# A change to a kernel

A Trainium2 kernel in raw Bass. Each change is traced through the code before it is run; then its result is given, and at the end why.

## The inputs

From the reference program:

~~~python
D_MODEL = 1024
BATCH = 1
SEQ = 256
DEPTH = 2
D_CONV = D_MODEL // 2
D_POOL = D_MODEL // 2
CONV_K = 31
POOL_WINDOWS = (2, 4, 8, 16)
N_POOL_GROUPS = len(POOL_WINDOWS)
POOL_GROUP = D_POOL // N_POOL_GROUPS
POOL_OUT_GROUP = D_MODEL // N_POOL_GROUPS
N_BRANCHES = 2
D_IN = 2 * D_CONV + D_POOL + N_BRANCHES * D_MODEL
N_EXPERT_GROUPS = 4
EXPERTS_PER_GROUP = 8
N_EXPERTS = N_EXPERT_GROUPS * EXPERTS_PER_GROUP
TOP_K = 2
D_EXPERT = D_MODEL // 4
N_MOD = 6
EPS = 1e-6
HEAD_DIM = 64
DIFF_HEADS = 4
DIFF_VDIM = 2 * HEAD_DIM
SB_HEADS = 8
DIFF_WIDTH = DIFF_HEADS * DIFF_VDIM
SB_WIDTH = SB_HEADS * HEAD_DIM
MIX_WIDTH = DIFF_WIDTH + SB_WIDTH
DIFF_QK = DIFF_HEADS * 2 * HEAD_DIM
SB_QK = SB_HEADS * HEAD_DIM
IN_WIDTH = 2 * DIFF_QK + DIFF_WIDTH + 2 * SB_QK + SB_WIDTH
Q_BLOCK = 128
PEER_HEADS = 8
N_KEYS = 128
N_EXPERTS_2 = N_KEYS * N_KEYS
PEER_TOPK = 16
HALF_Q = 128
QUERY_DIM = 2 * HALF_Q
TOKEN_CHUNK = 128
DEEPNORM_ALPHA = (2.0 * DEPTH) ** 0.25
LN_EPS = 1e-5
def setup_inputs(seed=0):
    out = dict(first_inputs(seed))
    for name, value in second_inputs(seed + 1).items():
        if name != "x":
            out[name + "_2"] = value
    return out
def setup_inputs(seed=0):
    import zlib
    import numpy as np
    out = dict(_drawn_inputs(seed))
    spreads = {}
    factors = {'conv_b': 3.312,
     'conv_ln_g': 2.701,
     'conv_ln_b': 4.582,
     'b_conv_out': 3.813,
     'b_router_group': 4.485,
     'b_router_expert': 4.693,
     'subln_g_2': 5.442}
    for name, (base, spread) in spreads.items():
        noise = np.random.default_rng([zlib.crc32(name.encode()), seed]).standard_normal(out[name].shape)
        drawn = base * np.exp(spread * noise) if base else spread * noise
        out[name] = __import__('jax').numpy.asarray(drawn.astype(out[name].dtype))
    for name, factor in factors.items():
        out[name] = (out[name] * factor).astype(out[name].dtype)
    return out
~~~

## The kernel

This version passes the check below. Parts that the changes do not touch are left out, as marked.

~~~python
import math
from contextlib import ExitStack
import concourse.bass as bass
import numpy as np
from concourse import mybir
F32 = mybir.dt.float32
BF16 = mybir.dt.bfloat16
F32R = mybir.dt.float32r
U32 = mybir.dt.uint32
I32 = mybir.dt.int32
ALU = mybir.AluOpType
ACT = mybir.ActivationFunctionType
AX = mybir.AxisListType
P = 128
D = 1024
T = 256
L = 2
KC = D // P
TH = T // P
CK = 31
DCONV = 512
CC = DCONV // P
# ... lines 23 to 34 left out
SLOTS = 3
TILE = 2048
HALF = TILE // 2
IN_T, POOL_T, CONV_T, OUT_T = 14, 1, 2, 4
J_IN = 0
J_POOL = J_IN + IN_T
# ... lines 41 to 47 stand in the diff
J_WO = IN2_T
J_WQ = J_WO + WO_T
J_KEY = J_WQ + WQ_T
J_U = J_KEY + KEY_T
J_V = J_U + U_T
# ... lines 53 to 58 stand in the diff
assert MOE_HOME + MOE_RING + MOE_X == MOE_SLOTS
WINDOWS = 2 * T + P
BLOCKS = [((3, 0, 128),),
# ... lines 62 to 92 left out
    at, out = 0, []
# ... lines 94 to 138 left out
ADA_SLOTS = 4
# ... lines 140 to 155 left out
LB = 3
UN_POOL, UN_CONV, UN_OUT, UN_ROUT = 14, 18, 22, 26
UNITS1 = 27
UN_WO, UN_WQ, UN_SC, UN_U = 12, 16, 24, 32
# ... lines 160 to 165 left out
    at, out = 0, {}
# ... lines 167 to 176 left out
def program(nc, w_ada, wstream, w_moe, x_in, params1, params2, consts, inv_count, out):
    ctx = ExitStack()
    with ctx:
        def sb(name, shape, dt=F32):
            return ctx.enter_context(nc.sbuf_tensor(name, shape, dt))
        def sem(name):
            return ctx.enter_context(nc.semaphore(name))
# ... lines 184 to 207 left out
        REGION = nc.sbuf_usable_end // 32 * 32 - 4 * 2 * KC * T
# ... lines 209 to 215 left out
        ada_home = nc.alloc_sbuf_tensor_at("ada_home", [P, 2, TILE], F32, offset=REGION)
        x_hi, x_lo = x_parts[:, 0], x_parts[:, 1]
# ... lines 218 to 221 left out
            return t[:, a:b]
        def area(at, n):
            return arena[:, at:at + n, :]
# ... lines 225 to 231 stand in the diff
        MEAN, RSTD = area(16, 1), area(18, 1)
        GA, GB = area(24, 8), area(32, 8)
        YA, YB = area(40, 8), area(48, 8)
        MIX, TMP1 = YA, GA
        VPAD = flat(64, 5)[:, 0:CC * (T + CK - 1)].rearrange("p (c t) -> p c t", c=CC)
        UP, CV = area(69, 4), area(73, 4)
        PPAD = [flat(77 + 5 * i, 5)[:, 0:CC * (T + 16)].rearrange("p (c t) -> p c t", c=CC) for i in range(4)]
        PLD = area(97, 4)
        CVN, CVS = area(116, 4), area(120, 4)
# ... lines 241 to 298 left out
        lin = [ctx.enter_context(nc.psum_tensor(f"lin{i}", [P, 512], F32))[:, :] for i in range(LB - 1)]
# ... lines 300 to 306 left out
        slot_free = [sem(f"slot_free{i}") for i in range(SLOTS)]
# ... lines 308 to 311 left out
        half_done = sem("half_done")
        first_loaded = [sem(f"first_loaded{k}") for k in range(KC // 2)]
        ada_loaded = [sem(f"ada_loaded{i}") for i in range(ADA_SLOTS)]
        ada_free = [sem(f"ada_free{i}") for i in range(ADA_SLOTS)]
# ... lines 316 to 327 left out
        lin_free = sem("lin_free")
# ... lines 329 to 332 left out
        pooled_ready, mixed_ready = sem("pooled_ready"), sem("mixed_ready")
# ... lines 334 to 349 left out
        x_hi_ready, x_lo_ready = sem("x_hi_ready"), sem("x_lo_ready")
# ... lines 351 to 373 left out
        def ada_groups_of(l):
            first, last = ada_range(l)
# ... lines 376 to 378 left out
        def _(sp):
# ... lines 380 to 382 left out
            def ada_tile(n):
                s = n % ADA_SLOTS
                sp.wait_ge(ada_free[s], n // ADA_SLOTS + 1)
                sp.dma_start(ada_slot[s], w_ada[KC + n]).then_inc(ada_loaded[s], 16)
            def block1_tile(l, j):
                s = j % SLOTS
                turn = l * (TILES1 // SLOTS) + j // SLOTS
                sp.wait_ge(slot_free[s], turn + 1)
                sp.dma_start(slot[s][:, :], wstream[turn * SLOTS + s]).then_inc(w_loaded[s], 16)
            def stream(first, n):
                with sp.Fori(0, n) as i:
                    for s in range(SLOTS):
                        sp.wait_ge(slot_free[s], first + i + 1)
                        sp.dma_start(slot[s][:, :], wstream[(first + i) * SLOTS + s]).then_inc(w_loaded[s], 16)
            def expert_tile(l, i, at):
# ... lines 398 to 401 left out
                elif i < MOE_SLOTS and s >= MOE_HOME:
                    sp.wait_ge(slot_free[s - MOE_HOME], (l + 1) * (TILES1 // SLOTS) + 1)
                sp.dma_start(moe_slot[s], w_moe[at]).then_inc(moe_loaded[s], 16)
            for l in range(L):
                first, last = ada_range(l)
# ... lines 407 to 419 left out
                for s in range(ADA_SLOTS):
                    sp.wait_ge(ada_free[s], last // ADA_SLOTS + 1)
                sp.wait_ge(mixed_ready, l + 1)
# ... lines 423 to 430 left out
            sp.wait_ge(slot_free[0], TILES // SLOTS + 1)
# ... lines 432 to 481 left out
        def _(pe):
# ... lines 483 to 497 left out
                    last.then_inc(stat_out, 1)
            def linear(count, j, rhs, unit, base_unit, chunks=None):
# ... lines 500 to 511 stand in the diff
                pe.sem_inc(slot_free[s], 1)
            for s in range(MOE_SLOTS):
# ... lines 514 to 520 stand in the diff
            pe.wait_ge(wide_ready, 1)
            zero_row = zeros[:, 0:1].to_broadcast([P, 512])
            def keep_going(bank, n):
                for _ in range(n):
                    mm(bank, zeros[:, :], zero_row, start=True, stop=True)
# ... lines 526 to 528 left out
            def half_tile(rings, c, j0, pairs, outs, closed, x_low=None, x_first=False, x_high=None, close=None):
                pe.wait_ge(hi_ready, pairs * 2 + c + 1)
                hi, lo = w_hi[c % 2], w_lo[c % 2]
                def add(out_, w, x, start, stop):
                    a, b = (x, w) if x_first else (w, x)
                    return mm(out_, a, b, start=start, stop=stop)
                for out_, terms in outs:
                    for i, (cols_, x) in enumerate(terms):
                        if x_high is not None and i % 2 == 0:
                            pe.wait_ge(x_high[0], x_high[1] + (i // 2 + 1))
                        add(out_, hi[:, cols_], x[0], start=(closed and i == 0), stop=False)
                if x_low is not None:
                    pe.wait_ge(*x_low)
                for out_, terms in outs:
                    for cols_, x in terms:
                        last = add(out_, hi[:, cols_], x[1], start=False, stop=False)
                last.then_inc(hi_used, 1)
                if c % 2 == 0:
                    pe.wait_ge(split_ready, pairs + c // 2 + 2)
                else:
                    j = j0 + c // 2
                    pe.wait_ge(slot_free[j % SLOTS], rings + j // SLOTS + 2)
                for out_, terms in outs:
                    for i, (cols_, x) in enumerate(terms):
                        last = add(out_, lo[:, cols_], x[0], start=False, stop=(closed and i == len(terms) - 1))
                    if close is not None:
                        if out_ is outs[-1][0]:
                            last.then_inc(half_done, 1)
                        mm(out_, zeros[:, :], zero_row, start=False, stop=True).then_inc(close, 1)
                if close is None:
                    last.then_inc(half_done, 1)
            def gather_bank(k):
                return acc[:, k % 7, :] if k % 7 < 4 else lin[k % 7 - 4]
            def whole_x(k):
                return slice(k * P, (k + 1) * P), (x_hi[:, k, :], x_lo[:, k, :])
# ... lines 564 to 577 left out
            def ada_tiles(first, last):
                for n in range(first, last):
                    s, k = n % ADA_SLOTS, n % KC
                    pe.wait_ge(ada_loaded[s], (n // ADA_SLOTS + 1) * 16)
                    ada_part(n // KC + 1, k, ada_slot[s], False).then_inc(ada_free[s], 1)
                    if k == KC - 1:
                        mm(ADA_SUM[:, :], zeros[:, :], zero_row, start=False, stop=True).then_inc(ada_summed, 1)
            for k in range(KC):
                if k % 2 == 0:
                    pe.wait_ge(first_loaded[k // 2], 32)
# ... lines 588 to 593 stand in the diff
                rings = l * (TILES1 // SLOTS)
                units = l * UNITS1
# ... lines 596 to 603 stand in the diff
                    ada_tiles(at, min(at + ADA_STEP, ada_range(l)[1]))
                    if j == MEAN_AT:
                        column_sum(l * 2 + 1, CV, CC)
                    elif j == VAR_AT:
                        column_sum(l * 2 + 2, SQ, CC)
                pe.wait_ge(pooled_ready, l + 1)
                w = loaded(rings, J_POOL)
                for g in range(CC):
                    pe.wait_ge(lin_free, units + UN_POOL + g + 1)
                    bank = lin[(UN_POOL + g) % LB]
# ... lines 614 to 616 left out
                    last.then_inc(slot_free[J_POOL % SLOTS] if g == CC - 1 else part_done, 1)
                pe.wait_ge(cvs_ready, l + 1)
                for j in range(CONV_T):
                    w = loaded(rings, J_CONV + j)[:, :].rearrange("p (k n) -> p k n", k=CC)
                    for half in range(2):
                        u = UN_CONV + 2 * j + half
                        pe.wait_ge(lin_free, units + u + 1)
                        for n in range(2):
                            for k in range(CC):
                                m = (2 * half + n) * P
# ... lines 627 to 635 stand in the diff
                keep_going(acc[:, 0, :], 13)
                pe.wait_ge(lin_free, units + UN_ROUT + 1)
                rw = par(par1, COL1, "router_w").rearrange("p (k n) -> p k n", k=KC)
                logits, no_rows = lin[UN_ROUT % LB][:, 0:TH * NR], zeros[:, 0:1].to_broadcast([P, TH * NR])
                mm(logits, zeros[:, :], no_rows, start=True, stop=False)
                for k in range(KC):
                    pe.wait_ge(h_ready, l * 2 * KC + (KC + k + 1))
                    for th in range(TH):
                        mm(logits[:, th * NR:(th + 1) * NR], H[:, k, th * P:(th + 1) * P], rw[:, k, :],
# ... lines 645 to 663 left out
                pe.wait_ge(lin_free, units + UNITS1 + LB)
# ... lines 665 to 687 left out
                def gate_up(p):
                    pe.wait_ge(act_ready, l * MOE_BLOCKS + p)
                    final = len(BLOCKS[p]) - 1
# ... lines 691 to 712 left out
                def down(p, read=None):
                    pe.wait_ge(act_t_ready, l * MOE_BLOCKS + p + 1)
                    pe.wait_ge(y_lo_ready, l * Y_PARTS + p)
                    final = len(BLOCKS[p]) - 1
# ... lines 717 to 755 left out
            norm_sum(2 * L, range(KC))
            keep_going(acc[:, 0, :], 13)
            with pe.Fori(0, L) as l:
# ... lines 759 to 772 stand in the diff
                        if v >= 1:
                            pe.wait_ge(lin_free, units + (QK_T + v + LB))
                        mm(bank[:, :], zeros[:, :], zero_row, start=True, stop=False)
                    outs = [(bank[:, th * T:(th + 1) * T],
                             [(slice(k * T, (k + 1) * T),
                               [x_parts[:, q, 4 * a + k, th * P:(th + 1) * P] for q in range(2)])
                              for k in range(KC // 2)]) for th in range(TH)]
                    half_tile(rings, 2 * (QK_T + v) + a, 0, pairs, outs, False, x_first=True)
                    if a == 1:
                        mm(bank[:, :], zeros[:, :], zero_row, start=False, stop=True).then_inc(values_done, 1)
                pe.wait_ge(alpha_made, 1)
                for j in range(QK_T):
                    pe.wait_ge(lin_free, units + j + 1)
# ... lines 786 to 797 left out
                def sb_scores(hh):
                    if hh >= 2:
                        pe.wait_ge(zs_ready, l * SH + hh - 1)
                    bank, r, c = sb_bank[hh % 2], sb_rows(hh), hh // 2
                    mm(bank[:, 0:T], SKT[r, c, 0:P], SQT[r, c, :], start=True, stop=True)
                    mm(bank[:, T:SW], SKT[r, c, P:T], SQT[r, c, P:T], start=True, stop=True).then_inc(z_done, 1)
                def sb_sums(hh):
# ... lines 805 to 807 left out
                    bank = sb_bank[hh % 2]
                    mm(bank[:, 0:T], later[:, :], LS[:, hh, 0:T], start=True, stop=False)
                    mm(bank[:, P:T], ones[:, :], LS[:, hh, T:SW], start=False, stop=True)
                    mm(bank[:, T:SW], later[:, :], LS[:, hh, T:SW], start=True, stop=True).then_inc(sums_done, 1)
# ... lines 812 to 821 left out
                pe.wait_ge(lin_free, units + QK_T + LB)
# ... lines 823 to 842 left out
                pe.wait_ge(lin_free, units + IN2_T + LB)
# ... lines 844 to 891 left out
                for t in range(J_WQ, J_WQ + WQ_T):
                    pe.wait_ge(lin_free, units + t + 1)
                    split_linear(t, l * 2 + 1 if t == J_WQ else None)
                pe.wait_ge(lin_free, units + UN_SC + LB)
                w = loaded(rings, J_KEY)[:, :].rearrange("p (s n) -> p s n", s=HP)
                for s in range(8):
                    th, q = divmod(s, 4)
                    pe.wait_ge(lin_free, units + UN_SC + s + 1)
# ... lines 900 to 903 left out
                    last.then_inc(slot_free[J_KEY % SLOTS] if s == 7 else part_done, 1)
# ... lines 905 to 908 left out
                with pe.Fori(0, HEAD) as i:
                    for s in range(SLOTS):
                        pe.wait_ge(lin_free, units + i * SLOTS + (UN_U + s + 1))
# ... lines 912 to 928 left out
                for c in range(C_TAIL, 2 * U_T):
                    if c % 2 == 0:
                        pe.wait_ge(lin_free, units + (UN_U + c // 2 + 1))
# ... lines 932 to 949 left out
        def _(act):
            A = nc.scalar.activation
            def gather_bank(k):
# ... lines 953 to 959 stand in the diff
                act.wait_ge(hi_used, number + c + 1)
# ... lines 961 to 967 stand in the diff
                    if final is not None:
                        act.wait_ge(gated, final)
                    last = A(act_hi[c % 2].unsqueeze(1), arena[:, bass.ds(arena_col, 1), :], ACT.Copy)
                last.then_inc(hi_ready, 1)
            def halves_done(number):
                act.wait_ge(half_done, number + 2)
            def unit1(l, u):
# ... lines 975 to 980 stand in the diff
                    tile_through(l * (TILES1 // SLOTS), J_POOL)
                elif u < UN_OUT:
                    tile_through(l * (TILES1 // SLOTS), J_CONV + (u - UN_CONV) // 2)
                else:
                    tile_through(l * (TILES1 // SLOTS), J_OUT + u - UN_OUT)
                return lin[u % LB]
            def unit2(l, u):
                count = l * (TILES2 // SLOTS) + L * (TILES1 // SLOTS)
# ... lines 989 to 995 stand in the diff
            def root(value, n):
                act.wait_ge(stat_out, value)
# ... lines 998 to 1011 left out
            act.sem_inc(lin_free, LB)
            act.wait_ge(small_loaded, 16)
            A(c_act[:, :], par(cst, COLC, "c"), ACT.Silu).then_inc(c_ready, 1)
            def ada_rows_out(group):
                act.wait_ge(ada_summed, group + 1)
                act.wait_ge(ada_turned, group)
                A(ADA_ROWS, ADA_SUM, ACT.Copy).then_inc(ada_rows, 1)
            def ada_mods_out(group):
                act.wait_ge(ada_turned, group + 1)
                A(mods[:, group * ADA_COLS:(group + 1) * ADA_COLS].rearrange("p (g c) -> p g c", g=4),
                  ADA_TURNED.rearrange("p (c g r) -> p g c r", c=4, g=4)[:, :, :, 0], ACT.Copy).then_inc(mods_ready, 1)
# ... lines 1023 to 1025 left out
            root(1, D)
            ada_rows_out(0)
            ada_mods_out(0)
# ... lines 1029 to 1038 stand in the diff
                        ada_mods_out(at // KC)
                    if (at + ADA_STEP) % KC == 0 and at + ADA_STEP <= ada_range(l)[1]:
                        ada_rows_out((at + ADA_STEP) // KC)
                    if j == VAR_AT:
# ... lines 1043 to 1049 left out
                for j in range(4):
                    bank = unit1(l, UN_POOL + j)
                    for n in range(2):
                        last = A(YB[:, 2 * j + n], bank[:, n * T:(n + 1) * T], ACT.Identity,
                                 scale=ps[:, 2 * j + n:2 * j + n + 1])
                    last.then_inc(lin_free, 1)
                bo = par(par1, COL1, "b_out")
                for j in range(4):
                    bank = unit1(l, UN_CONV + j)
                    for n in range(2):
# ... lines 1060 to 1067 stand in the diff
                    square(2 * j + 1)
                root(l * 4 + 4, D)
                modulated(1, l * 2 * KC + KC, l * 2 + 2)
                for i, b in enumerate((0, 2, 1, 3)):
                    act.wait_ge(tok_turned, l * 2 + i // 2 + 1)
                    A(XTOK[0][:, b * 512:(b + 1) * 512], acc[:, b, :], ACT.Copy).then_inc(tok_hi, 1)
                act.wait_ge(rl_ready, l + 1)
                A(RT[:, 200:210], RT[:, 200:210], ACT.Exp).then_inc(re_ready, 1)
                for k in range(KC):
                    act.wait_ge(gathered, l * KC + k + 1)
                    A(XS[:, k, 0:2 * T], gather_bank(k), ACT.Copy).then_inc(gather_out, 1)
                act.wait_ge(attr_done, l + 1)
                A(XA[:, 0:2 * T], stat[0:AT_N, :], ACT.Copy).then_inc(attr_out, 1)
# ... lines 1081 to 1094 left out
                for p in range(MOE_BLOCKS):
# ... lines 1096 to 1101 left out
                    act.wait_ge(y_done, l * Y_PARTS + p)
                    act.wait_ge(spread_ready, l * MOE_BLOCKS + p)
                    A(BACK, TURNED[:, 0:2 * P + 4], ACT.Copy).then_inc(act_t_ready, 1)
# ... lines 1105 to 1116 stand in the diff
                if k % 2 == 1:
                    last.then_inc(x_hi_ready, 1)
            for k in range(KC):
                A(xT[:, k, :], H[:, k], ACT.Copy).then_inc(x_chunks, 1)
# ... lines 1121 to 1127 stand in the diff
                    which, half = divmod(j, 2)
                    A((DQ, DK, SQT, SKT)[which][:, 2 * half:2 * half + 2],
                      unit2(l, j)[:, :].rearrange("p (c t) -> p c t", c=2), ACT.Copy).then_inc(lin_free, 1)
                def values_out(v):
                    act.wait_ge(values_done, l * len(VALUE_TILES) + (v + 1))
                    which, half = divmod(v, 2)
                    A((DV, SV)[which][:, :, half * T:(half + 1) * T],
                      lin[1][:, :].rearrange("p (c t) -> p c t", c=2), ACT.Copy).then_inc(lin_free, 1)
                act.wait_ge(lam_in, l + 1)
                A(lamb[:, 2:4], lamb[:, 0:2], ACT.Exp).then_inc(lam_exp, 1)
                def ln_normalized(n, name_g, name_b):
# ... lines 1139 to 1145 left out
                    for k in range(KC):
# ... lines 1147 to 1151 left out
                        elif n == 0:
                            last.then_inc(lin_free, 1)
# ... lines 1154 to 1161 left out
                def move(d):
                    b, h = divmod(d, DH)
                    act.wait_ge(tr_done, l * 8 + d + 1)
                    A(ATT_T[:, h, 0:b + 1, b * P:(b + 1) * P],
                      lin[0][:, 0:(b + 1) * P].rearrange("p (k q) -> p k q", k=b + 1),
                      ACT.Copy).then_inc(tr_out, 1)
# ... lines 1168 to 1206 left out
                for w4 in range(2):
                    act.wait_ge(spv_done, l * 2 + w4 + 1)
                    A(x_hi[:, 4 + 2 * w4:6 + 2 * w4], sb_bank[w4][:, :].rearrange("p (c t) -> p c t", c=2),
                      ACT.Copy).then_inc(spv_hi, 1)
# ... lines 1211 to 1213 left out
                for j in range(WQ_T):
                    if j < WQ_T - 1:
                        high_part(rings, 2 * (J_WQ + j) + 2, 0, pairs)
                        high_part(rings, 2 * (J_WQ + j) + 3, 0, pairs)
                    else:
                        high_part(rings, 0, J_U, pairs + LIN2_T)
                    A(QT[:, 2 * j:2 * j + 2], unit2(l, UN_WQ + j)[:, :].rearrange("p (c t) -> p c t", c=2),
                      ACT.Copy).then_inc(lin_free, 1)
                for s in range(8):
                    th, q = divmod(s, 4)
# ... lines 1224 to 1230 stand in the diff
                      lin[(UN_U + j) % LB][:, :].rearrange("p (c t) -> p c t", c=2), ACT.Gelu).then_inc(lin_free, 1)
                def u_steps(i):
                    for s in range(SLOTS):
                        high_part(rings + i, 2 * s + 1, J_U, pairs + i * 3)
                        high_part(rings + i, 2 * s + 2, J_U, pairs + i * 3)
# ... lines 1236 to 1248 left out
                A(gatesT, acc[:, 3, 0:T], ACT.Copy).then_inc(ptr_out, 1)
                def gelu_parts(t):
                    done = tokens_gated(t)
                    bank = lin[(UN_U + t) % LB][:, :].rearrange("p (c t) -> p c t", c=2)
# ... lines 1253 to 1284 left out
        def _(dve):
            V = nc.vector
            TT, TS, STT = V.tensor_tensor, V.tensor_scalar, V.scalar_tensor_tensor
# ... lines 1288 to 1296 left out
            def squares(src, dst):
                for c in halves_of(dst):
                    TT(dst[:, c], src[:, c], src[:, c], ALU.mult).then_inc(stat_in, 1)
            def scaled():
                for k in range(KC):
                    TT(H[:, k], xT[:, k], RSTD[:, 0], ALU.mult).then_inc(scaled_x, 1)
            def low_part(c, j, number, arena_col=None):
                dve.wait_ge(hi_ready, number + c + 1)
                if arena_col is not None:
                    TT(act_lo[c % 2].unsqueeze(1), arena[:, bass.ds(arena_col, 1), :], act_hi[c % 2].bitcast(F32).unsqueeze(1),
                       ALU.subtract).then_inc(act_lo_ready, 1)
                dve.wait_ge(half_done, number + c + 1)
                TT(w_lo[c % 2][:, :], slot[j % SLOTS][:, (c % 2) * HALF:(c % 2 + 1) * HALF], w_hi[c % 2][:, :].bitcast(F32),
                   ALU.subtract).then_inc(slot_free[j % SLOTS] if c % 2 else split_ready, 1)
# ... lines 1311 to 1318 left out
            for l in range(L):
                units = l * UNITS1
                def moved(u):
                    dve.wait_ge(lin_free, units + u + 1 + LB)
                rstd(l * 3 + 1)
                scaled()
                def modulation(layer, a, b, q, name, groups):
                    bias = par(par1, COL1, "b_ada")
                    dve.wait_ge(mods_ready, groups)
                    TT(mod[:, a:b], mods[:, layer * 6 * KC + a:layer * 6 * KC + b], bias[:, a:b], ALU.add)
                    dve.drain()
                    s = (3 * q + 1) * KC
                    STT(gain[:, q * KC:(q + 1) * KC], mod[:, s:s + KC], 1.0, par(par1, COL1, name), ALU.add, ALU.mult)
                    dve.drain().then_inc(mod_made, 1)
                if l == 0:
# ... lines 1334 to 1344 stand in the diff
                    moved(2 * half + 1)
                    TT(VPAD[:, cs, CK - 1:], UA[:, cs], SG[:, cs], ALU.mult)
                    dve.drain()
                    for c in both:
# ... lines 1349 to 1364 stand in the diff
                dve.drain()
                for s in range(4):
                    w = 1 << s
                    src = PPAD[s]
                    c = slice(s, CC)
# ... lines 1370 to 1406 stand in the diff
                    n = int(np.prod(shape))
                    v = RT[:, a:a + n]
# ... lines 1409 to 1430 left out
                TT(lge, logits[:, :, NG:NR], rb[:, :, NG:NR], ALU.add).then_inc(lin_free, 1)
# ... lines 1432 to 1469 left out
                TT(flats[2], flats[0], flats[1], ALU.add).then_inc(onehot_ready, 1)
# ... lines 1471 to 1481 left out
                place, number = RT2[:, 644:676], RT2[:, 676:708]
# ... lines 1483 to 1577 left out
                def y_low(p):
                    dve.wait_ge(y_hi_ready, l * Y_PARTS + p + 1)
                    if p < MOE_BLOCKS - 1:
                        STT(Y_LO[:, :], duo[:, :, :].rearrange("p b n -> p (b n)"), slot_w[:, p % 2:p % 2 + 1],
                            Y_HI[:, :].bitcast(F32), ALU.mult, ALU.subtract).then_inc(y_lo_ready, 1)
                    else:
                        for n in range(2):
                            c = slice(n * 512, (n + 1) * 512)
                            dve.wait_ge(y_hi_ready, l * Y_PARTS + p + 1 + n)
                            STT(Y_LO[:, c], duo[:, n, :], slot_w[:, p % 2:p % 2 + 1], Y_HI[:, c].bitcast(F32),
                                ALU.mult, ALU.subtract).then_inc(y_lo_ready, 1)
# ... lines 1589 to 1607 left out
                else:
                    TS(ALPHA_I, ident[:, :], ALPHA, None, ALU.mult)
                    TT(later[:, :], later[:, :], ident[:, :], ALU.add)
                    V.memset(EPS_COL, EPS2)
                    dve.drain().then_inc(alpha_made, 1)
                for n in range(KC):
                    if n % 2 == 0:
                        dve.wait_ge(moe_done, l * 4 + n // 2 + 1)
# ... lines 1616 to 1629 stand in the diff
            def ln_statistics(done, root_value):
                for b in range(4):
# ... lines 1632 to 1637 left out
                TS(LN_STD, LN_MV[:, :, 1], EPS2, None, ALU.add).then_inc(var_ready, 1)
# ... lines 1639 to 1643 left out
                for b in range(2):
                    TS(ZN[:, 0, b * 512:(b + 1) * 512], acc[:, b, :], LN_SCALE[:, 0:1], LN_SHIFT[:, 0:1],
                       ALU.mult, ALU.add).then_inc(near_ready, 1)
            def ln_split(done):
# ... lines 1648 to 1650 left out
                for j in range(4):
                    c = slice(2 * j, 2 * j + 2)
                    dve.wait_ge(x_chunks, done + (KC + j + 1))
                    V.tensor_copy(x_hi[:, c, :], xT[:, c, :]).then_inc(x_hi_ready, 1)
# ... lines 1655 to 1658 left out
            with dve.Fori(0, L) as l:
                units = l * UNITS2 + BASE2
                stat0 = l * 4 + (L * 4 + 1)
# ... lines 1662 to 1668 stand in the diff
                lq = par(par2, COL2, "lam_q")
                TT(LAM_PRODUCTS, lq, par(par2, COL2, "lam_k"), ALU.mult)
                dve.drain()
                V.tensor_reduce(lamb[:, 0:2], LAM_PRODUCTS.rearrange("p (q n) -> p q n", q=2), AX.X, ALU.add)\
                    .then_inc(lam_in, 1)
                dve.wait_ge(lam_exp, l + 1)
                TT(lamb[:, 4:5], lamb[:, 3:4], lamb[:, 2:3], ALU.subtract)
# ... lines 1676 to 1692 left out
                def combined(d):
# ... lines 1694 to 1704 left out
                    STT(ATT[d % 2][:, 0, 0:kv], EXO[d % 2][:, 1, 0:kv], rsm[:, a + 3:a + 4],
                        EXO[d % 2][:, 0, 0:kv], ALU.mult, ALU.add).then_inc(att_ready, 1)
                def sb_scaled(hh):
                    dve.wait_ge(z_done, l * SH + hh + 1)
                    STT(ZS[:, hh], sb_bank[hh % 2][:, 0:SW], HD ** -0.5, MASKED, ALU.mult, ALU.add).then_inc(zs_ready, 1)
                def sb_softplus(q):
                    pair = slice(2 * q, 2 * q + 2)
                    dve.wait_ge(l1_ready, l * (SH // 2) + (q + 1))
                    STT(LS[:, pair], ZS[:, pair], 0.0, LS[:, pair], ALU.max, ALU.add).then_inc(sp_ready, 1)
                def sb_exponents(q):
                    for hh in (2 * q, 2 * q + 1):
                        dve.wait_ge(sums_done, l * SH + hh + 1)
                        TT(WW[:, hh], ZS[:, hh], sb_bank[hh % 2][:, 0:SW], ALU.subtract).then_inc(wl_ready, 1)
# ... lines 1718 to 1738 left out
                V.tensor_copy(x_hi[:, 0:4, :], MIXT[:, 0:4]).then_inc(mixt_hi, 1)
                dve.drain()
                TT(x_lo[:, 0:4, :], MIXT[:, 0:4], x_hi[:, 0:4, :].bitcast(F32), ALU.subtract).then_inc(mixt_split, 1)
                for w4 in range(2):
                    dve.wait_ge(spv_hi, l * 2 + w4 + 1)
                    c = slice(4 + 2 * w4, 6 + 2 * w4)
                    last = TT(x_lo[:, c, :], sb_bank[w4][:, :].rearrange("p (c t) -> p c t", c=2),
                              x_hi[:, c, :].bitcast(F32), ALU.subtract)
                last.then_inc(mixt_split, 1)
                for c in range(2 * J_WO + 1, 2 * J_WQ + 2):
                    low_part(c, c // 2, number)
                ln_statistics(l * 8, root0 + 1)
# ... lines 1751 to 1757 stand in the diff
                        if s % step == step - 1:
                            yield
                    dve.drain()
# ... lines 1761 to 1848 left out
                def gated_columns(t):
# ... lines 1850 to 1852 left out
                    if done > 0:
                        a = arena[:, 2 * t:2 * t + 2, 0:done]
                        bank = lin[(UN_U + t) % LB][:, :].rearrange("p (c t) -> p c t", c=2)
                        TT(a, a, bank[:, :, 0:done], ALU.mult).then_inc(lin_free, 1)
                    else:
                        dve.sem_inc(lin_free, 1)
# ... lines 1859 to 1880 left out
                ln_split(l * 8 + 4).then_inc(x_lo_ready, 1)
                dve.drain().then_inc(layer_end2, 1)
            dve.drain().then_inc(final_ready, 1)
def kernel(**inputs):
# ... lines 1885 to 1892 left out
    def k_tiles(w, order=None):
        n = w.shape[1] // 256
        t = w.reshape(-1, P, n, 256).transpose(2, 1, 0, 3).reshape(n, P, -1)
        return t if order is None else t[order]
    stream = np.zeros((TILES, P, TILE), f32)
    at = 0
    def put(t):
        nonlocal at
        stream[at:at + t.shape[0], :, 0:t.shape[2]] = t
        at += t.shape[0]
# ... lines 1903 to 1912 stand in the diff
        put(f["w_o_2"][l].reshape(WO_T, 2, P, D).transpose(0, 2, 1, 3).reshape(WO_T, P, -1))
        put(halved(k_tiles(f["w_query_2"][l])))
        put(f["sub_keys_2"][l].transpose(3, 0, 1, 2).reshape(1, P, -1))
        u = f["expert_u_2"][l].reshape(P, U_T, 2, KC, P)
        put(u.transpose(1, 4, 2, 3, 0).reshape(U_T, P, -1))
        v = f["expert_v_2"][l].reshape(P, U_T, 2 * D)
        put(v.transpose(1, 0, 2))
# ... lines 1920 to 1956 left out
~~~

## The check

Each version is built for the chip and then run in the instruction-level simulator with its race detector on. The run must end, and the outputs must be finite and agree with the reference within bounds. A version can fail by a data race, a semaphore race, a deadlock, NaN or inf, wrong values, a read of memory that it has not written, or a refusal by the build. The simulator fills memory that was never written with NaN and refuses most reads of bytes that still belong to an earlier tile.

## Change 1, to the kernel above

~~~diff
--- before.py
+++ after.py
@@ -41,7 +41,7 @@
 J_CONV = J_POOL + POOL_T
 J_OUT = J_CONV + CONV_T
 TILES1 = J_OUT + OUT_T
-MEAN_AT, VAR_AT = 10, 12
+MEAN_AT, VAR_AT = 11, 12
 IN2_T, WO_T, WQ_T, KEY_T, U_T = 12, 4, 8, 1, NK // 2
 QK_T = 8
 VALUE_TILES = range(QK_T, IN2_T)
@@ -53,6 +53,13 @@
 TILES2 = J_V + U_T
 TILES = L * (TILES1 + TILES2)
 LIN2_T = IN2_T + WO_T + WQ_T
+THREE = (1, 3, 5, 7, 9, 11, 12, 13)
+PAIR_OF = {j: m for m, j in enumerate(THREE + tuple(range(J_OUT, J_OUT + OUT_T)))}
+PAIRS1 = len(PAIR_OF)
+PAIR_BASE2 = L * PAIRS1
+X_BASE2 = 2 * L
+LOWS_AT = {(0, 0): [(3, 0)], (0, 1): [(3, 1)], (0, 6): [(5, 0)], (0, 7): [(5, 1)], (0, 14): [(7, 0)],
+           (1, 0): [(7, 1)], (1, 5): [(9, 0)], (1, 6): [(9, 1)], (1, 12): [(11, 0)], (1, 13): [(11, 1)]}
 PAIRS2 = LIN2_T + 2 * U_T
 MOE_SLOTS = 13
 MOE_HOME, MOE_RING, MOE_X = 9, 2, 2
@@ -225,7 +232,7 @@
         def flat(at, n):
             return arena[:, at:at + n, :].rearrange("p a b -> p (a b)")
         FIRST_ADA = [flat(at, 8) for at in (24, 32, 40, 48, 64, 72, 80, 88)]
-        ada_slot = [ada_home[:, i, :] for i in range(2)] + [flat(56, 8), flat(101, 8)]
+        ada_slot = [flat(at, 8) for at in (40, 48, 56, 101)]
         ADA_ROWS = flat(109, 2)
         SQ, H = area(0, 8), area(8, 8)
         UA, SG = area(16, 4), area(20, 4)
@@ -500,12 +507,12 @@
                 w = loaded(count, j)
                 pe.wait_ge(lin_free, base_unit + unit + 1)
                 bank = lin[unit % LB]
-                wv = w[:, :].rearrange("p (k n) -> p k n", k=KC)
+                wv = w[:, :].rearrange("p (n k m) -> p n k m", n=2, k=KC)
                 for n in range(2):
                     for k in range(KC):
                         if n == 0 and chunks is not None:
                             pe.wait_ge(h_ready, chunks + k + 1)
-                        last = mm(bank[:, n * T:(n + 1) * T], wv[:, k, n * P:(n + 1) * P], rhs[:, k, :],
+                        last = mm(bank[:, n * T:(n + 1) * T], wv[:, n, k, :], rhs[:, k, :],
                                   start=(k == 0), stop=(k == KC - 1))
                 last.then_inc(slot_free[j % SLOTS], 1)
             for s in range(SLOTS):
@@ -514,7 +521,7 @@
                 pe.sem_inc(moe_free[s], 1)
             pe.sem_inc(half_done, 2)
             pe.sem_inc(hi_used, 2)
-            for s in range(ADA_SLOTS):
+            for s in range(2, ADA_SLOTS):
                 pe.sem_inc(ada_free[s], 1)
             pe.wait_ge(consts_made, 1)
             pe.wait_ge(zeros_made, 1)
@@ -588,6 +595,8 @@
                 if k == 4:
                     norm_sum(0, range(KC))
                 last = ada_part(0, k, FIRST_ADA[k], True)
+                if k in (2, 3):
+                    last.then_inc(ada_free[k - 2], 1)
             last.then_inc(ada_summed, 1)
             ada_turn(0)
             for l in range(L):
@@ -596,8 +605,19 @@
                 if l >= 1:
                     norm_sum(2 * l, range(KC))
                     keep_going(acc[:, 0, :], 13)
+                def three_pass(j, unit, event=None):
+                    pe.wait_ge(lin_free, units + unit + 1)
+                    for n in range(2):
+                        first = n == 0 and event is not None
+                        half_tile(rings, n, j, l * PAIRS1 + PAIR_OF[j],
+                                  [(lin[unit % LB][:, n * T:(n + 1) * T], [whole_x(k) for k in range(KC)])], True,
+                                  (x_lo_ready, event + 1) if first else None,
+                                  x_high=(x_hi_ready, event * (KC // 2)) if first else None)
                 for j in range(IN_T):
-                    linear(rings, J_IN + j, H, j, units, l * 2 * KC if j == 0 else None)
+                    if j in PAIR_OF:
+                        three_pass(J_IN + j, j, 2 * l if j == THREE[0] else None)
+                    else:
+                        linear(rings, J_IN + j, H, j, units, l * 2 * KC if j == 0 else None)
                     at = ada_range(l)[0] + ADA_STEP * j
                     if at % KC == 0 and j > 0 and at <= ada_range(l)[1]:
                         ada_turn(at // KC)
@@ -627,9 +647,8 @@
                                 last = mm(lin[u % LB][:, n * T:(n + 1) * T], w[:, k, m:m + P], CVS[:, k, :],
                                           start=(k == 0), stop=(k == CC - 1))
                         last.then_inc(slot_free[(J_CONV + j) % SLOTS] if half else part_done, 1)
-                pe.wait_ge(mixed_ready, l + 1)
                 for j in range(OUT_T):
-                    linear(rings, J_OUT + j, MIX, UN_OUT + j, units)
+                    three_pass(J_OUT + j, UN_OUT + j, 2 * l + 1 if j == 0 else None)
                     if j >= 1:
                         norm_sum(2 * l + 1, range(2 * j - 2, 2 * j))
                 norm_sum(2 * l + 1, range(2 * OUT_T - 2, 2 * OUT_T))
@@ -759,14 +778,14 @@
                 rings = l * (TILES2 // SLOTS) + L * (TILES1 // SLOTS)
                 units = l * UNITS2 + BASE2
                 stat0 = l * 4 + (L * 4 + 1)
-                pairs = l * PAIRS2
+                pairs = l * PAIRS2 + PAIR_BASE2
                 def split_linear(t, event=None):
                     for n in range(2):
                         first = n == 0 and event is not None
                         half_tile(rings, 2 * t + n, 0, pairs,
                                   [(lin[t % LB][:, n * T:(n + 1) * T], [whole_x(k) for k in range(KC)])], True,
-                                  (x_lo_ready, event + 1) if first else None,
-                                  x_high=(x_hi_ready, event * (KC // 2)) if first else None)
+                                  (x_lo_ready, X_BASE2 + event + 1) if first else None,
+                                  x_high=(x_hi_ready, (X_BASE2 + event) * (KC // 2)) if first else None)
                 def value_half(v, a):
                     bank = lin[1]
                     if a == 0:
@@ -953,7 +972,7 @@
                 return acc[:, k % 7, :] if k % 7 < 4 else lin[k % 7 - 4]
             def tile_through(rings, j):
                 act.wait_ge(slot_free[j % SLOTS], rings + j // SLOTS + 2)
-            def high_part(rings, c, j0, pairs, arena_col=None, final=None):
+            def high_part(rings, c, j0, pairs, arena_col=None, final=None, before=-1):
                 j = j0 + c // 2
                 number = pairs * 2
                 act.wait_ge(w_loaded[j % SLOTS], (rings + j // SLOTS + 1) * 16)
@@ -961,7 +980,8 @@
                 if c % 2 == 0:
                     act.wait_ge(split_ready, pairs + c // 2 + 1)
                 else:
-                    act.wait_ge(slot_free[(j - 1) % SLOTS], rings + (j - 1) // SLOTS + 2)
+                    j_odd = j + before
+                    act.wait_ge(slot_free[j_odd % SLOTS], rings + j_odd // SLOTS + 2)
                 last = A(w_hi[c % 2][:, :], slot[j % SLOTS][:, (c % 2) * HALF:(c % 2 + 1) * HALF], ACT.Copy)
                 if arena_col is not None:
                     act.wait_ge(half_done, number + c + 1)
@@ -975,6 +995,8 @@
                 part = {14: 1, 15: 2, 16: 3, UN_CONV: 4, UN_CONV + 2: 5, UN_ROUT: 6}
                 if u in part:
                     act.wait_ge(part_done, l * PARTS1 + part[u])
+                elif u in PAIR_OF:
+                    halves_done(2 * (l * PAIRS1 + PAIR_OF[u]) + 2)
                 elif u < UN_POOL:
                     tile_through(l * (TILES1 // SLOTS), J_IN + u)
                 elif u < UN_CONV:
@@ -989,7 +1011,7 @@
                 if UN_SC <= u < UN_SC + 7:
                     act.wait_ge(part_done, l * PARTS2 + (L * PARTS1 + u - UN_SC + 1))
                 elif u < UN_SC:
-                    halves_done(l * (2 * PAIRS2) + (2 * u + 2))
+                    halves_done(l * (2 * PAIRS2) + (2 * PAIR_BASE2 + 2 * u + 2))
                 else:
                     tile_through(count, J_KEY)
                 return lin[u % LB]
@@ -1029,10 +1051,20 @@
             for l in range(L):
                 units = l * UNITS1
                 modulated(0, l * 2 * KC, l * 2 + 1)
+                act.drain()
+                for q in range(KC // 2):
+                    A(x_hi[:, 2 * q:2 * q + 2], H[:, 2 * q:2 * q + 2], ACT.Copy).then_inc(x_hi_ready, 1)
+                def high_of(j, c):
+                    m = PAIR_OF[j]
+                    behind = [t for t in PAIR_OF if PAIR_OF[t] == m - 1]
+                    high_part(l * (TILES1 // SLOTS), c, j, l * PAIRS1 + m, before=(behind[0] if behind else -1) - j)
                 dsts = [UA[:, 0:2], SG[:, 0:2], UA[:, 2:4], SG[:, 2:4], UP[:, 0:2], UP[:, 2:4]]
                 dsts += [GA[:, 2 * q:2 * q + 2] for q in range(4)] + [GB[:, 2 * q:2 * q + 2] for q in range(4)]
                 for j, dst in enumerate(dsts):
                     func = ACT.Copy if j in (0, 2, 4, 5) else ACT.Sigmoid
+                    if j + 1 < IN_T and j + 1 in PAIR_OF:
+                        high_of(j + 1, 0)
+                        high_of(j + 1, 1)
                     A(dst, unit1(l, j)[:, :].rearrange("p (c t) -> p c t", c=2), func).then_inc(lin_free, 1)
                     at = ada_range(l)[0] + ADA_STEP * j
                     if at % KC == 0 and j > 0 and at <= ada_range(l)[1]:
@@ -1060,8 +1092,13 @@
                         last = A(YA[:, 2 * j + n], bank[:, n * T:(n + 1) * T], ACT.Identity,
                                  bias=bo[:, 2 * j + n:2 * j + n + 1])
                     last.then_inc(lin_free, 1)
+                    if j in (1, 2):
+                        high_of(J_OUT, j - 1)
                 root_table()
                 for j in range(OUT_T):
+                    if j + 1 < OUT_T:
+                        high_of(J_OUT + j + 1, 0)
+                        high_of(J_OUT + j + 1, 1)
                     act.wait_ge(x_added, l * ADDS1 + j + 1)
                     square(2 * j)
                     act.wait_ge(lin_free, units + UN_OUT + j + 1 + LB)
@@ -1105,12 +1142,12 @@
                 y_high(MOE_BLOCKS - 1)
                 root_table()
                 if l + 1 == L:
-                    high_part(L * (TILES1 // SLOTS), 0, 0, 0)
+                    high_part(L * (TILES1 // SLOTS), 0, 0, PAIR_BASE2)
                 for n in range(KC):
                     act.wait_ge(x_added, l * ADDS1 + OUT_T + n + 1)
                     square(n)
                 root(l * 4 + 5, D)
-            high_part(L * (TILES1 // SLOTS), 1, 0, 0)
+            high_part(L * (TILES1 // SLOTS), 1, 0, PAIR_BASE2)
             for k in range(KC):
                 act.wait_ge(scaled_x, L * 2 * KC + k + 1)
                 last = A(x_hi[:, k, :], H[:, k], ACT.Copy)
@@ -1121,7 +1158,7 @@
             with act.Fori(0, L) as l:
                 units = l * UNITS2 + BASE2
                 rings = l * (TILES2 // SLOTS) + L * (TILES1 // SLOTS)
-                pairs = l * PAIRS2
+                pairs = l * PAIRS2 + PAIR_BASE2
                 for j in range(QK_T):
                     high_part(rings, 2 * j + 2, 0, pairs)
                     high_part(rings, 2 * j + 3, 0, pairs)
@@ -1224,7 +1261,7 @@
                     A(SC[th][:, 4 * q:4 * q + 4, :],
                       unit2(l, UN_SC + s)[:, :].rearrange("p (a n) -> p a n", a=4),
                       ACT.Copy).then_inc(lin_free, 1)
-                pairs = l * PAIRS2 + LIN2_T
+                pairs = l * PAIRS2 + (PAIR_BASE2 + LIN2_T)
                 def gelu(j, i):
                     halves_done(pairs * 2 + i * 6 + (2 * j + 2))
                     A(arena[:, bass.ds(i * 6 + 2 * j, 2), :],
@@ -1334,11 +1371,20 @@
                     dve.wait_ge(par1_loaded, 16)
                     modulation(0, 0, 2 * KC, 0, "norm_g", 1)
                     dve.drain().then_inc(layer_end1, 1)
+                for q in range(KC // 2):
+                    dve.wait_ge(x_hi_ready, 2 * l * (KC // 2) + q + 1)
+                    last = TT(x_lo[:, 2 * q:2 * q + 2], H[:, 2 * q:2 * q + 2], x_hi[:, 2 * q:2 * q + 2].bitcast(F32),
+                              ALU.subtract)
+                last.then_inc(x_lo_ready, 1)
+                def low_of(j, c):
+                    low_part(c, j, 2 * (l * PAIRS1 + PAIR_OF[j]))
+                low_of(1, 0)
+                low_of(1, 1)
                 dve.wait_ge(pads_made, l + 1)
                 cw = par(par1, COL1, "conv_w").rearrange("p (c k) -> p c k", c=CC)
                 cb = par(par1, COL1, "conv_b")
                 def tap(dst, c, k):
-                    STT(dst[:, c, :], VPAD[:, c, bass.ds(k, T)], cw[:, c, bass.ds(k, 1)], dst[:, c, :], ALU.mult, ALU.add)
+                    STT(dst[:, c, :], VPAD[:, c, k:k + T], cw[:, c, k:k + 1], dst[:, c, :], ALU.mult, ALU.add)
                 for half in range(2):
                     both = (2 * half, 2 * half + 1)
                     cs = slice(2 * half, 2 * half + 2)
@@ -1349,16 +1395,19 @@
                         TS(CV[:, c, :], VPAD[:, c, 0:T], cw[:, c, 0:1], cb[:, c:c + 1], ALU.mult, ALU.add)
                         TS(CVN[:, c, :], VPAD[:, c, 1:1 + T], cw[:, c, 1:2], None, ALU.mult)
                     dve.drain()
-                    with dve.Fori(0, (CK - 3) // 4) as k4:
-                        for k in (2, 4):
-                            for c in both:
-                                tap(CV, c, k4 * 4 + k)
-                                tap(CVN, c, k4 * 4 + (k + 1))
-                            dve.drain()
+                    for g in range((CK - 3) // 2):
+                        for c in both:
+                            tap(CV, c, 2 * g + 2)
+                            tap(CVN, c, 2 * g + 3)
+                        for tile in LOWS_AT.get((half, g), []):
+                            low_of(*tile)
+                        dve.drain()
                     for c in both:
                         tap(CV, c, CK - 1)
                     dve.drain()
                     TT(CV[:, cs], CV[:, cs], CVN[:, cs], ALU.add)
+                    for tile in LOWS_AT.get((half, (CK - 3) // 2), []):
+                        low_of(*tile)
                 dve.drain().then_inc(stat_in, 2)
                 moved(5)
                 V.tensor_copy(PPAD[0][:, :, 16:], UP)
@@ -1370,37 +1419,52 @@
                     dst = PPAD[s + 1][:, c, 16:] if s < 3 else PLD[:, c, :]
                     TT(dst, src[:, c, 16:], src[:, c, 16 - w:16 + T - w], ALU.add)
                     dve.drain()
+                low_of(12, 0)
                 dve.wait_ge(inv_loaded, 16)
                 for s in range(3):
                     TT(PLD[:, s, :], PPAD[s + 1][:, s, 16:], invc[:, s, :], ALU.mult)
                 TT(PLD[:, 3, :], PLD[:, 3, :], invc[:, 3, :], ALU.mult)
                 dve.drain()
                 TT(PLD, PLD, UP, ALU.subtract).then_inc(pooled_ready, 1)
+                low_of(12, 1)
                 dve.wait_ge(stat_out, l * 4 + 2)
                 TS(MEAN[:, 0, :], stat[:, 0:T], 1.0 / DCONV, None, ALU.mult)
                 dve.drain()
                 TT(CVN, CV, over(MEAN, CC), ALU.subtract)
                 dve.drain()
                 squares(CVN, SQ[:, 0:CC, :])
+                low_of(13, 0)
+                low_of(13, 1)
                 rstd(l * 3 + 2)
                 TT(CVN, CVN, over(RSTD, CC), ALU.mult).then_inc(cvn_ready, 1)
                 modulation(l, 2 * KC, 6 * KC, 1, "ffn_g", ADA_GROUPS * (l + 1))
+                moved(UN_POOL + 3)
                 for u in range(4):
                     c = slice(2 * u, 2 * u + 2)
-                    if u == 0:
-                        moved(UN_POOL + 3)
                     TT(YB[:, c], YB[:, c], GB[:, c], ALU.mult)
+                for u in range(4):
+                    c = slice(2 * u, 2 * u + 2)
                     moved(UN_CONV + u)
                     TT(YA[:, c], YA[:, c], GA[:, c], ALU.mult)
                     dve.drain()
+                    TT(x_hi[:, c], YA[:, c], YB[:, c], ALU.add).then_inc(x_hi_ready, 1)
                     TT(MIX[:, c], YA[:, c], YB[:, c], ALU.add)
+                    dve.drain()
+                    last = TT(x_lo[:, c], MIX[:, c], x_hi[:, c].bitcast(F32), ALU.subtract)
+                    if u in (1, 2):
+                        low_of(J_OUT, u - 1)
+                last.then_inc(x_lo_ready, 1)
                 dve.drain().then_inc(mixed_ready, 1)
                 for j in range(OUT_T):
-                    dve.wait_ge(slot_free[(J_OUT + j) % SLOTS], l * (TILES1 // SLOTS) + (J_OUT + j) // SLOTS + 2)
+                    if j + 1 < OUT_T:
+                        low_of(J_OUT + j + 1, 0)
+                    dve.wait_ge(half_done, 2 * (l * PAIRS1 + PAIR_OF[J_OUT + j]) + 4)
                     for n, done in enumerate((x_added, lin_free)):
                         k = 2 * j + n
                         STT(xT[:, k], lin[(UN_OUT + j) % LB][:, n * T:(n + 1) * T], mod[:, 2 * KC + k:2 * KC + k + 1],
                             xT[:, k], ALU.mult, ALU.add).then_inc(done, 1)
+                    if j + 1 < OUT_T:
+                        low_of(J_OUT + j + 1, 1)
                 rstd(l * 3 + 3)
                 scaled()
                 def r(a, *shape):
@@ -1616,14 +1680,14 @@
                     STT(xT[:, n], accT[:, n, :], mod[:, 5 * KC + n:5 * KC + n + 1], xT[:, n],
                         ALU.mult, ALU.add).then_inc(x_added, 1)
                 if l + 1 == L:
-                    low_part(0, 0, 0)
+                    low_part(0, 0, 2 * PAIR_BASE2)
                 dve.drain().then_inc(layer_end1, 1)
             rstd(L * 3 + 1)
             fg = par(cst, COLC, "final_g")
             for k in range(KC):
                 STT(H[:, k], xT[:, k], fg[:, k:k + 1], RSTD[:, 0], ALU.mult, ALU.mult).then_inc(scaled_x, 1)
             for k in range(KC):
-                dve.wait_ge(x_hi_ready, k // 2 + 1)
+                dve.wait_ge(x_hi_ready, X_BASE2 * (KC // 2) + k // 2 + 1)
                 last = TT(x_lo[:, k, :], H[:, k], x_hi[:, k, :].bitcast(F32), ALU.subtract)
             last.then_inc(x_lo_ready, 1)
             dve.drain().then_inc(layer_end2, 1)
@@ -1662,7 +1726,7 @@
                 root0 = l * 2 + (L * 3 + 1)
                 def moved2(u):
                     dve.wait_ge(lin_free, units + u + 1 + LB)
-                number = l * (2 * PAIRS2)
+                number = l * (2 * PAIRS2) + 2 * PAIR_BASE2
                 for c in range(1, 2 * QK_T + 1):
                     low_part(c, c // 2, number)
                 dve.wait_ge(par2_loaded, l * 16 + 16)
@@ -1751,7 +1815,7 @@
                 ln_split(l * 8).then_inc(x_lo_ready, 1)
                 for c in range(2 * J_WQ + 2, 2 * LIN2_T):
                     low_part(c, c // 2, number)
-                number = l * (2 * PAIRS2) + 2 * LIN2_T
+                number = l * (2 * PAIRS2) + (2 * PAIR_BASE2 + 2 * LIN2_T)
                 def top16(vals, work, n, step, topv, topi):
                     for s in range(n):
                         V.max(topv[:, s, 0:8], vals[:, s, :])
@@ -1903,10 +1967,10 @@
     def halved(t):
         return t.reshape(-1, P, KC, 2, P).transpose(0, 1, 3, 2, 4).reshape(-1, P, TILE)
     for l in range(L):
-        put(k_tiles(f["w_in"][l], [0, 2, 1, 3] + list(range(4, 14))))
+        put(halved(k_tiles(f["w_in"][l], [0, 2, 1, 3] + list(range(4, 14)))))
         put(f["pool_w"][l].transpose(1, 0, 2).reshape(1, P, -1))
         put(f["w_conv_out"][l].reshape(CC, P, 2, 512).transpose(2, 1, 0, 3).reshape(2, P, -1))
-        put(k_tiles(f["w_out"][l]))
+        put(halved(k_tiles(f["w_out"][l])))
     for l in range(L):
         t = k_tiles(f["w_in_2"][l])
         put(np.stack([halved(t[j])[0] for j in (0, 1, 2, 3, 6, 7, 8, 9)] + [t[j] for j in (4, 5, 10, 11)]))
~~~

### Trace

1. The hunks in order.
- `MEAN_AT` goes from 10 to 11.
- New tables: `THREE`, `PAIR_OF`, `PAIRS1`, `PAIR_BASE2`, `X_BASE2`, `LOWS_AT`.
- `ada_slot` 0 and 1 move from `ada_home` to arena 40 and 48.
- `linear` reads weights as `p (n k m)`.
- `ada_free` is seeded only for slots 2 and 3; slots 0 and 1 are released by the k = 2, 3 matmuls.
- PE: `three_pass` serves the `THREE` tiles and all out tiles; the `mixed_ready` wait goes.
- Block 2 on PE, ACT and DVE gets offsets `PAIR_BASE2` and `X_BASE2`.
- `high_part` takes `before`; `unit1` gets a `PAIR_OF` branch.
- ACT writes `x_hi` in block 1 and calls `high_of`.
- DVE writes `x_lo`, calls `low_of`, unrolls the taps, splits the mix, and gates out tiles on `half_done`.
- Host: `halved` on `w_in` and `w_out`.

2. Constants. `J_POOL` = 14, `J_CONV` = 15, `J_OUT` = 17, `TILES1` = 21, so a layer is 7 turns of 3 slots. `PAIR_OF` maps 1, 3, 5, 7, 9, 11, 12, 13 to 0..7 and tiles 17, 18, 19, 20 to 8..11. `PAIRS1` = 12, `PAIR_BASE2` = 24, `X_BASE2` = 4. The keys are tile numbers. Units are numbered differently: pool 14..17, conv 18..21, out 22..25.

3. Weight layout. `halved` yields (half, k, 128 columns) per partition. `linear` reads `wv[:, n, k, :]`, and `half_tile` reads columns `k * P` of one 1024-column half. Both agree with the host order, including in-tiles that stay on `linear`.

4. Ada slots. Is arena 40 or 48 overwritten before the first ada tiles are consumed? `FIRST_ADA[2]` is at 40 and `FIRST_ADA[3]` at 48. `last.then_inc(ada_free[k - 2], 1)` gives `ada_free[0]` at k = 2 and `ada_free[1]` at k = 3, and `ada_tile` waits for 1 on its first use. The counts agree with the removed seeds. Reuse against YA and YB in layer 1 depends partly on lines 407 to 419, which are left out. `x_parts` now needs the memory that `ada_home` may have shared, but its placement is also left out.

5. Block 1 pipeline, first trip. Tile 1 has m = 0. ACT's `high_of(1, 0)` and `(1, 1)` come before `unit1(0, 0)`. For c = 1 `before` is -1 - 1, so `j_odd` = -1: slot 2, value -1 + 2 = 1, the seed of `slot_free`. DVE's `low_of(1, 0)` waits `hi_ready` 1 and `half_done` 1, met by the seed of 2. PE half 0 then adds one to `half_done` and half 1 another, giving 4. `unit1` for u = 1 asks `halves_done(2)`, which is 4. That matches.

6. Middle trip. Tile 5 has m = 2. `high_of(5, 1)` waits on tile 3's slot: slot 0, value 1 + 2 = 3, posted by `low_part(1, 3, 2)`, which `LOWS_AT[(0, 1)]` issues. `low_of(5, 0)` at (0, 6) waits `half_done` ≥ 5, meaning three halves are done (tile 1 both, tile 3 first). PE reaches those without a later DVE result. For l = 1 and m = 0, `j_odd` = -1 gives slot 2 at value 7 + 1 = 8, which is tile 20's release (6 + 2). That is right as well.

7. Does moving `MEAN_AT` close a cycle? PE does tile 11, then the mean sum, which needs CV. DVE issues tile 11's low halves at (1, 12) and (1, 13), before CV's increment of `stat_in`. Tile 12's lows come after it, and PE runs tile 12 only after the mean sum. Tile 12's lows precede the squares that the sum at `VAR_AT` needs. Tile 13's lows follow the squares and precede `rstd`. The order is acyclic. After tile 13, `half_done` stands at 2 + 8 * 2 = 18.

8. `unit1` for every unit that reaches it. `part` catches 14, 15, 16, 18, 20 and 26. The next branch is `elif u in PAIR_OF`, placed before `elif u < UN_POOL`. In-units 0..13 resolve properly, since there unit and tile number coincide. What happens to u = 17, which is `UN_POOL + 3`? It is not in `part`. It is a key of `PAIR_OF`, because tile 17 is `J_OUT`. So the old wait for the pool tile is replaced by `halves_done(2 * (0 + 8) + 2)`, that is `half_done` ≥ 18 + 2 = 20.

9. Who can raise `half_done` from 18 to 20? Only the two `half_tile` calls for pair 8, the first output tile; the pool and conv matmuls post `slot_free` and `part_done`. PE's pair 8 begins with `pe.wait_ge(hi_ready, pairs * 2 + c + 1)` = 17. The first 16 `hi_ready` increments are from tiles 1 to 13. The 17th comes from `high_of(J_OUT, 0)`, which ACT issues inside the conv loop at j = 1, after `unit1(l, UN_POOL + 3)` in ACT's own stream. ACT is stopped at that very unit, so the increment never comes.

10. Could another route free it? DVE waits `moved(UN_POOL + 3)`, which needs ACT's `last.then_inc(lin_free, 1)` for that same unit, before it makes any mix half. `x_hi_ready` and `x_lo_ready` for the mix are therefore missing too. PE can do no more than the conv units its free banks permit, and those leave `half_done` alone. The cycle is ACT on PE's pair 8, PE on ACT's high half. No seed breaks it, since 2 was counted already. u = 19, `UN_CONV + 1`, would meet the same fault with m = 10.

11. Remaining places. In the mix, `x_hi` and `MIX` are each written from YA and YB, with `MIX` in place over YA after `x_hi` has read it elementwise. `x_lo` follows a drain. The out tiles' `half_done` wait is 2m + 4: for m = 8 it is 20, the right completion count there. Block 2's offsets match its totals: 24 pairs and 4 splits of x before the final one. Placement of `w_hi`, `w_lo` and `x_parts` over block 1 buffers is in left-out lines.

12. Weighing. The printed lines give one certain fault in layer 0 on every schedule: unit 17 is looked up in a table keyed by tile, and ACT waits for `half_done` 20 while the count can reach only 18. An overlap race in unseen placements is possible but unsupported. The forecast is that the run stops with ACT, PE and DVE waiting on each other.

Verdict before the run: it deadlocks (chance of passing: 3 in 100).

### Result

The version deadlocked.

~~~text
DeadlockException: Deadlock detected!
simulate(): machine quiescent with 56 timeline(s) still parked — deadlock:
  core 0 I-13010: parked on SemWait { wait: SyncWait { sync_type: semaphore, id: 110, ant_name: Some("half_done"), wait_mode: sem_ge_imm, wait_value: Some(20), wait_reg: None }, receive_overhead_ns: 8 }
  core 0 I-154: parked on SemWait { wait: SyncWait { sync_type: semaphore, id: 104, ant_name: Some("slot_free1"), wait_mode: sem_ge_imm, wait_value: Some(7), wait_reg: None }, receive_overhead_ns: 0 }
  core 0 I-16065: parked on SemWait { wait: SyncWait { sync_type: semaphore, id: 140, ant_name: Some("lin_free"), wait_mode: sem_ge_imm, wait_value: Some(21), wait_reg: None }, receive_overhead_ns: 7 }
[cut]
~~~

## Trying a fix

Steps 8 to 10 found this: `half_done` 20 is ACT's wait in `unit1` for unit 17. PE's `lin_free` 21 is unit 20's bank, needing unit 17's release. SP's `slot_free1` 7 needs tile 16. Unit 19 repeats the slip, so the lookup must stop below `UN_POOL`.

~~~diff
--- before.py
+++ after.py
@@ -996,5 +996,5 @@
                 if u in part:
                     act.wait_ge(part_done, l * PARTS1 + part[u])
-                elif u in PAIR_OF:
+                elif u < UN_POOL and u in PAIR_OF:
                     halves_done(2 * (l * PAIRS1 + PAIR_OF[u]) + 2)
                 elif u < UN_POOL:
~~~

Unit 17 falls back to tile 14's `slot_free` and unit 19 to tile 15's, both posted before pair 8 starts. ACT can then issue the high halves, with `half_done` at 18 as the low halves require. No count changes. The first run never reached the output tiles, so a race between `x_parts`, which those tiles now read, and expert loads issued after `mixed_ready` may have stayed hidden in left-out placements. That is the main risk; a pass is still more likely. Chance of passing: 72 in 100.

The patched version passed the check.

The run confirms that `half_done` 20 was the blocking wait and that nothing hidden behind it fails this check; the patched version was not run on a chip. The patch cures the fault and gives up no overlap and no part of the change. Unit 19 had no run of its own. The cause gives `lin_free` 21 to "PE's" wait; the message names no engine, and DVE's `moved(UN_POOL + 3)` asks for 21 too. The `x_parts` risk was a guess at left-out lines.

## Why change 1 failed

The rule comes from the code: `PAIR_OF` is keyed by tile number, while `unit1` looks up a unit number in it. A tile's number is also the number of its one unit only for the in-tiles, 0 to 13. Before the change, `unit1` chose its wait by the `part` table and then by ranges of units, so unit 17, the last of tile 14, reached the `J_POOL` wait. By the code's own counts a chip would wait for ever too; not run.

The trace in hindsight. The forecast of the trace was right, and step 8 decided it. Step 9 is false in "PE's pair 8 begins with `pe.wait_ge(hi_ready". `three_pass` first waits `lin_free` for unit 22, which is 23, and the count stops at 20. Step 10 is false for the same reason in "PE on ACT's high half": PE cannot pass conv unit 20. The circle through ACT still stands. Step 4, on the ada slots and `x_parts`, and the end of step 11 rested on left-out lines; the patched version settles those doubts for the check only.

To carry over. When a new table is keyed by tile number and a dispatch tests it with unit numbers, evaluate the test for every unit. For each match, find whether the awaited count belongs to that unit's own work, and whether its increment depends on work later in the waiting engine's own queue.
